# A change to a kernel

A Trainium2 kernel in raw Bass. Each change is traced through the code before it is run; then its result is given, and at the end why.

## The inputs

From the reference program:

~~~python
D_MODEL = 1024
BATCH = 1
SEQ = 256
DEPTH = 2
N_META = 16
ATT_BLOCK = 128
ATT_HEADS = 16
ATT_HEAD_DIM = 64
DN_HEADS = 8
DN_HEAD_DIM = 128
DN_CONV = 4
DN_CHUNK = 64
FFN_DIM = 2816
FFN_CONV = 3
N_ATTN_LAYERS = (DEPTH + 1) // 2
N_DN_LAYERS = DEPTH // 2
ATT_HD = ATT_HEADS * ATT_HEAD_DIM
DN_HD = DN_HEADS * DN_HEAD_DIM
ATT_IN = 4 * ATT_HD + ATT_HEADS
DN_IN = 4 * DN_HD + 2 * DN_HEADS
EPS = 1e-6
NEG = -1e30
N_A = DEPTH // 2
N_B = DEPTH - N_A
H_A = 16
NOPE_A = 64
ROPE_A = 32
V_A = 64
Q_LORA = 768
KV_LORA = 256
WIDTH_A = H_A * V_A
QBLOCK = 128
H_B = 16
HD_B = 64
WIDTH_B = H_B * HD_B
MOBA_BLOCK = 256
MOBA_TOPK = 3
QCHUNK = 8
THETA = 10000.0
LN_EPS = 1e-5
RMS_EPS = 1e-6
ALPHA = (2 * DEPTH) ** 0.25
BETA = (8 * DEPTH) ** (-0.25)
_drawn_inputs = setup_inputs
def setup_inputs(seed=0):
    out = dict(first_inputs(seed))
    for name, value in second_inputs(seed + 1).items():
        if name != "x":
            out[name + "_2"] = value
    return out
def setup_inputs(seed=0):
    import zlib
    import numpy as np
    out = dict(_drawn_inputs(seed))
    spreads = {}
    factors = {'mla_q_norm_2': 8.0, 'mla_kv_norm_2': 8.0}
    for name, (base, spread) in spreads.items():
        noise = np.random.default_rng([zlib.crc32(name.encode()), seed]).standard_normal(out[name].shape)
        drawn = base * np.exp(spread * noise) if base else spread * noise
        out[name] = __import__('jax').numpy.asarray(drawn.astype(out[name].dtype))
    for name, factor in factors.items():
        out[name] = (out[name] * factor).astype(out[name].dtype)
    return out
~~~

## The kernel

This version passes the check below. Parts that the changes do not touch are left out, as marked.

~~~python
from contextlib import ExitStack
import numpy as np
import concourse.bass as bass
from concourse import mybir
F32 = mybir.dt.float32
F32R = mybir.dt.float32r
ALU = mybir.AluOpType
ACT = mybir.ActivationFunctionType
AX = mybir.AxisListType.X
P = 128
D = 1024
KT = D // P
META = 16
# ... lines 14 to 38 left out
def tables():
# ... lines 40 to 65 left out
    def causal(blocks):
        parts = []
        for q0, q1 in blocks:
            q = np.arange(q0, q0 + P)[:, None]
            k = np.arange(blocks[0][0], q1)[None, :]
            parts.append(np.where(k <= q, 0.0, NEG))
# ... lines 72 to 75 left out
    t["later"] = np.where(i >= j, 0.0, NEG)
# ... lines 77 to 98 left out
def table_columns():
    at, where = 0, {}
    for name, a in tables().items():
        where[name] = (a.shape[0], at, a.shape[1])
        at += a.shape[1]
    return where, at
# ... lines 105 to 108 left out
def param_columns():
    at, where = 0, {}
    for name, n in PARAMS:
        where[name] = (at, n)
        at += n
    return where, at
# ... lines 115 to 139 left out
        before = self.base + self.n
# ... lines 141 to 148 left out
def build(nc, x, table, params, rows, w, out):
# ... lines 150 to 152 left out
    with ctx:
# ... lines 154 to 157 left out
        banks = ctx.enter_context(nc.psum_tensor("banks", [P, 8, 512], F32))
        bank = [banks[:, i, :] for i in range(8)]
# ... lines 160 to 310 left out
        dn = {n: sem("dn_" + n) for n in (
# ... lines 312 to 314 left out
            "osq", "osum", "row_used", "oroot", "ohi", "olo", "oinv", "onorm", "ospread", "zero", "pads", "bgt_out", "eg", "ot", "block", "low", "v_last", "gates", "rows8", "unit", "from")}
# ... lines 316 to 346 left out
        def product(dst, q, w0, src, k, cols, first, last, m_cols=P):
# ... lines 348 to 391 left out
                    with sp.Fori(4, 7) as u:
                        load(u)
                    sp.wait_ge(ht_done, 4)
                    load_rows(h_flat, "ln_g2")
                    with sp.Fori(7, n) as u:
                        load(u)
                elif n > 1:
                    with sp.Fori(1, n) as u:
                        load(u)
            for i in range(4):
                t, n = divmod(i, 2)
                sp.wait_ge(fin_done, i + 1)
                sp.dma_start(out[:, t, n * HALF_D:(n + 1) * HALF_D], y_tm[:, t, n * HALF_D:(n + 1) * HALF_D]).then_inc(stored, 16)
            sp.wait_ge(stored, 4 * 16)
        FULL, TAIL, LAST = (0, T), (META - 4, T), (META, T)
        SPANS = {"pre0": FULL, "post0": FULL, "pre1": FULL, "post1": FULL, "pre2": FULL, "post2": TAIL, "pre3": TAIL}
        REDUCE = [(f"pre{i}", KT) if k % 2 == 0 else (f"post{i}", KT) for i in range(4) for k in (0, 1)][:-1]
        sq0, red_no, tot = {}, {}, 0
        for n_, (name, tiles) in enumerate(REDUCE):
            sq0[name], red_no[name] = tot, n_
            tot += tiles
        root_no = {n: i + 1 for i, (n, _) in enumerate(REDUCE)}
        def width(cols):
            return (cols[1] - cols[0]) // GROUPS
        def grouped(ap):
            return ap.rearrange("p (g t) -> p g t", g=GROUPS)
        def spread_of(cols):
            return banks[:, 4:8, SPREAD_AT:SPREAD_AT + width(cols)]
        def square(act, src, name, j, cols):
            n = sq0[name] + j
            wait(act, sq_used, n - SLOTS + 1)
            nc.scalar.activation(sq[:, n % SLOTS, cols[0]:cols[1]], src, ACT.Square).then_inc(sq_ready, 1)
        def sum_tile(pe, name, j, tiles, cols, static_j=None, where=7):
            n = sq0[name] + j
            pe.wait_ge(sq_ready, n + 1)
            sj = j if static_j is None else static_j
            first = static_j is None and j == 0
            last = static_j is None and j == tiles - 1
            home = sj % 2 if name in ("post0", "post1", "post2") else n % SLOTS
            n_t = width(cols)
            for g in range(GROUPS):
                at = cols[0] + g * n_t
                mm = nc.tensor.matmul(bank[where][ROW * g:ROW * (g + 1), 0:n_t], ones[:, 0:ROW], sq[:, home, at:at + n_t],
                                      start=first, stop=last)
            mm.then_inc(sq_used, 1)
        def spread_pe(pe, name):
            pe.wait_ge(inverse_done, root_no[name])
            n_t = SPANS[name][1] - SPANS[name][0]
            n_t //= GROUPS
            src = rstd
            for g in range(GROUPS):
                r = slice(ROW * g, ROW * (g + 1))
                mm = nc.tensor.matmul(bank[4 + g][:, SPREAD_AT:SPREAD_AT + n_t], ones[r, :], src[r, 0:n_t], start=True, stop=True)
            mm.then_inc(spread_done, 1)
        def prime(act, name):
            n = PRIMES.index(name)
            wait(act, primed, n)
            nc.scalar.activation(prime_out[:], eps["rms"], ACT.Sqrt).then_inc(primed, 1)
        PRIMES = ["pre0", "post0", "post1", "post2", "post3", "ln1", "ln2"]
        def rms_root(act, name, count, cols, dst, where=7, e="rms_row"):
            act.wait_ge(sq_used, sq0[name] + dict(REDUCE)[name])
            n_t = width(cols)
            nc.scalar.activation(dst[:, 0:n_t], bank[where][:, 0:n_t], ACT.Sqrt,
                                 bias=eps[e], scale=float(ROW * ROW) / count).then_inc(root_done, 1)
        def invert_root(dve, name, cols, src, dst):
            dve.wait_ge(root_done, root_no[name])
            nc.vector.reciprocal(dst[:, 0:width(cols)], src[:, 0:width(cols)]).then_inc(inverse_done, 1)
            dve.wait_ge(spread_done, root_no[name])
        def pre_norm_act(act, name, cols, h_base, between=None):
            for j in range(KT):
                if h_base is None:
                    if j % (KT // 2) == 0:
                        act.wait_ge(tokens_in[j // (KT // 2)], 16)
                else:
                    act.wait_ge(h_ready, h_base + j + 1)
                square(act, h[:, j, cols[0]:cols[1]], name, j, cols)
            if between:
                between()
            rms_root(act, name, D, cols, root, where=3)
            x_split_act(act, m, cols, KT * int(name[3]), (xt_ready, KT * int(name[3])))
# ... lines 472 to 480 stand in the diff
                nc.scalar.activation(x_hi[:, j, cols[0]:cols[1]], src[:, j, cols[0]:cols[1]], ACT.Copy).then_inc(xh_ready, 1)
        def x_split_dve(dve, src, cols, base, j):
            dve.wait_ge(xh_ready, base + j + 1)
            nc.vector.tensor_tensor(x_lo[:, j, cols[0]:cols[1]], src[:, j, cols[0]:cols[1]],
                                    x_hi[:, j, cols[0]:cols[1]].bitcast(F32), ALU.subtract).then_inc(x_ready, 1)
        def pre_norm_dve(dve, st, name, gain, cols):
            invert_root(dve, name, cols, root, rstd)
            base = KT * int(name[3])
            for j in range(KT + 1):
                if j < KT:
                    nc.vector.scalar_tensor_tensor(grouped(m[:, j, cols[0]:cols[1]]), grouped(h[:, j, cols[0]:cols[1]]),
                                                   gain[:, j:j + 1], spread_of(cols), ALU.mult, ALU.mult).then_inc(xt_ready, 1)
                if j:
                    x_split_dve(dve, m, cols, base, j - 1)
        def post_norm_dve(dve, st, name, gain, cols):
            invert_root(dve, name, cols, root, rstd)
            c0, c1 = cols
            marks = []
            for j in range(KT + 2):
                if j < KT:
                    marks.append(st(nc.vector.scalar_tensor_tensor(
                        grouped(m[:, j, c0:c1]), grouped(m[:, j, c0:c1]), gain[:, j:j + 1], spread_of(cols), ALU.mult, ALU.mult)))
                if 2 <= j < KT + 2:
                    st.settle(marks[j - 2])
                    nc.vector.tensor_tensor(h[:, j - 2, c0:c1], h[:, j - 2, c0:c1], m[:, j - 2, c0:c1],
                                            ALU.add).then_inc(h_ready, 1)
        def out_part(pe, wname, norm, src, cols, first_wait, j, ks):
            c0, c1 = cols
            if ks[0] == 0:
                if j >= 4:
                    pe.wait_ge(sq_ready, sq0[norm] + j - 3)
                weights_here(pe, wname, j // 4, j % 4)
            for k in ks:
                if j == 0 and first_wait:
                    first_wait(pe, k)
                mm = product(bank[j % 4][:, c0:c1], j % 4, k * P, src, k, cols, k == 0, k == KT - 1)
            if ks[-1] == KT - 1:
                mm.then_inc(chunk_used, 1)
        def tail_pe(pe):
            g, cols = PAIRS, FULL
            def o_wait(pe_, k):
                pe_.wait_ge(o_ready, k + 1)
            def part(j, k0, k1):
                out_part(pe, "w_attn_out", "post0", o_op, cols, o_wait, j, range(k0, k1))
            def add(j):
                sum_tile(pe, "post0", j, KT, cols)
            last = KT - 1
            pe.wait_ge(q_ready, g)
            part(0, 0, 4)
            pe_scores(pe, 0, PAIRS - 1)
            part(0, 4, last)
            part(1, 0, last)
            pe.wait_ge(v_ready, g)
            part(2, 0, 4)
            pe_transposes(pe, 0, PAIRS - 1)
            part(2, 4, last)
            pe_outputs(pe, 0, PAIRS - 1)
            pe.wait_ge(gate_ready, g)
            part(3, 0, 4)
            for j in range(3):
                part(j, last, KT)
            part(3, 4, KT)
            add(0)
            part(4, 0, KT)
            add(1)
            add(2)
            part(5, 0, KT)
            add(3)
            add(4)
            part(6, 0, KT)
            add(5)
            part(7, 0, KT)
            add(6)
            add(7)
        def down_pe(pe):
            wname, norm, (c0, c1) = "w_down0", "post1", FULL
            def tile(j, jr):
                if jr >= 2 or not isinstance(j, int):
                    pe.wait_ge(sq_ready, sq0[norm] + j - 1)
                k = 0
                for q in range(4):
                    weights_here(pe, wname, j, q)
                    for t_ in range(chunk_width(wname, q) // P):
                        if isinstance(j, int) and j == 0:
                            pe.wait_ge(hid_ready, k + 1)
                        mm = product(bank[4 + jr % 2][:, c0:c1], q, t_ * P, hid_op, k, FULL, k == 0, k == FT - 1)
                        k += 1
                    mm.then_inc(chunk_used, 1)
            def add(j, static=None):
                sum_tile(pe, norm, j, KT, FULL, static_j=static)
# ... lines 571 to 809 left out
        X_BASE = {"pre0": 0, "pre1": 8, "pre2": 16, "pre3": 24}
        def small_pe(pe, name, dst, width):
            for q in range(4):
                weights_here(pe, name, 0, q)
                for t_ in range(2):
                    k = 2 * q + t_
                    pe.wait_ge(x_ready, {"w_forget": X_BASE["pre0"], "w_beta_a": X_BASE["pre2"]}[name] + k + 1)
# ... lines 817 to 1273 left out
        O_SPREAD = [(0, 0)] + [(4, n * width(TAIL)) for n in range(DNH - 1)]
# ... lines 1275 to 1278 left out
        def dn_pe(pe):
# ... lines 1280 to 1285 left out
            def head_sum(d, which):
                pos = d + DNH * which
                pe.wait_ge(dn["sq"], 2 * d + which + 1)
                n_t = width(FULL)
# ... lines 1290 to 1347 left out
            def prepare(h):
# ... lines 1349 to 1353 left out
                if h == DNH - 1:
                    keep_clock(6)
# ... lines 1356 to 1387 left out
            keep_clock(8)
# ... lines 1389 to 1396 left out
            keep_clock(12, 3)
# ... lines 1398 to 1440 left out
                    src = d_in if n < DNH else d_tr
                    mm = nc.tensor.transpose(bank[4 + n % 2][0:C, cc], src[:, n % DNH, cc], ident[0:C, 0:C])
                mm.then_inc(dn["t"], 1)
            for n in range(TURN_FIRST):
                turn(n)
            for n in range(DNH, LEVELS * DNH + 4):
                if n < LEVELS * DNH:
                    x_of(n)
                if n >= LEVELS * DNH and n - 2 < LEVELS * DNH:
                    pe.wait_ge(dn["d_in"], (LEVELS - 1) * DNH)
                    keep_clock(4, 4)
                if DNH <= n - 2 < LEVELS * DNH:
                    update(n - 2)
                if TURN_FIRST + n - DNH < DNH:
                    turn(TURN_FIRST + n - DNH)
                if DNH <= n - 3 < (LEVELS - 1) * DNH:
                    turn(n - 3)
                if turn_at(n) is not None:
                    turn_values(turn_at(n))
                elif n < 3 * DNH:
                    turned = sum(turn_at(k) is not None for k in range(n))
                    wait(pe, dn["vt_out"], turned - 1)
                    keep_clock(1, 6 + turned % 2)
            keep_clock(7, 4)
            def squares(hd):
                pe.wait_ge(dn["osq"], hd + 1)
                if hd == 0:
                    pe.wait_ge(dn["s_new"], 2 * DNH)
                n_t = width(TAIL)
                for g in range(GROUPS):
                    at = TAIL[0] + g * n_t
                    mm = nc.tensor.matmul(bank[6][ROW * g:ROW * (g + 1), 0:n_t], tb("two_of")[:, ROW - hd:2 * ROW - hd],
                                          sq[:, hd % 2, at:at + n_t], start=hd == 0, stop=hd == DNH - 1)
                mm.then_inc(dn["osum"], 1)
            for c in range(NC):
                cc = slice(c * C, (c + 1) * C)
                def first_half(hd):
                    g = c * DNH + hd
                    if c:
                        pe.wait_ge(dn["s_new"], g - DNH + 1)
                        wait(pe, dn["r"], g - 1 - DNH)
                        nc.tensor.matmul(bank[hd % 2][0:C, 0:P], kn_all[:, hd, cc], s_t[:, hd, :], start=True,
                                         stop=True).then_inc(dn["ks"], 1)
                def second_half(hd):
                    g = c * DNH + hd
                    if c:
                        pe.wait_ge(dn["r"], g + 1 - DNH)
                        rhs = r_st[:, hd % 2, :]
                    else:
                        rhs = vb_all[:, hd, 0, :]
                        if hd == 0:
                            pe.wait_ge(dn["d"], LEVELS * DNH)
                            pe.wait_ge(dn["vt_out"], DNH)
                    wait(pe, dn["u_out"], g - 1)
                    nc.tensor.matmul(bank[2 + hd % 2][0:C, 0:P], d_tr[:, hd, cc], rhs, start=True, stop=True).then_inc(dn["u"], 1)
                def third(hd):
                    g = c * DNH + hd
                    pe.wait_ge(dn["u_out"], g + 1)
                    wait(pe, dn["o_out"], g - 1)
                    if c:
                        nc.tensor.matmul(bank[4 + hd % 2][:, 0:C], s_t[:, hd, :], qd_all[:, hd, cc], start=True, stop=False)
                    nc.tensor.matmul(bank[4 + hd % 2][:, 0:C], u_st[:, hd % 2, :], qk_all[:, hd, cc], start=c == 0,
                                     stop=True).then_inc(dn["o"], 1)
                    if c < NC - 1:
                        wait(pe, dn["s_new"], g - 1)
                        nc.tensor.matmul(bank[6 + hd % 2][:, 0:P], kd_all[:, hd, c, :], u_st[:, hd % 2, :], start=True,
                                         stop=True).then_inc(dn["s_up"], 1)
                for hd in range(DNH + (2 if c < NC - 1 else 4)):
                    if hd < DNH:
                        first_half(hd)
                    if 0 <= hd - 1 < DNH:
                        second_half(hd - 1)
                    if 0 <= hd - 2 < DNH:
                        third(hd - 2)
                    if c == NC - 1 and hd >= 4:
                        squares(hd - 4)
            def spread_o(hd):
                n_t, (b0, at) = width(TAIL), O_SPREAD[hd]
                for g in range(GROUPS):
                    r = slice(ROW * g, ROW * (g + 1))
# ... lines 1521 to 1530 stand in the diff
                    out_part(pe, "w_dn_out", "post2", o_op, TAIL, None, j, [k])
            pe.wait_ge(dn["olo"], KT)
            for j in range(4):
                out_part(pe, "w_dn_out", "post2", o_op, TAIL, None, j, [KT - 2, KT - 1])
            def add(j):
                sum_tile(pe, "post2", j, KT, TAIL)
            add(0)
            out_part(pe, "w_dn_out", "post2", o_op, TAIL, None, 4, range(KT))
            add(1)
            add(2)
            out_part(pe, "w_dn_out", "post2", o_op, TAIL, None, 5, range(KT))
            add(3)
            add(4)
            out_part(pe, "w_dn_out", "post2", o_op, TAIL, None, 6, range(KT))
            add(5)
            out_part(pe, "w_dn_out", "post2", o_op, TAIL, None, 7, range(KT))
            add(6)
            add(7)
        def dn_conv_w(d, which, tap):
            cw = pr("dn_conv").rearrange("p (h a t) -> p h a t", h=DNH, a=3)
            return cw[:, d, which, tap:tap + 1]
        def dn_act(act, st):
            bb = slice(32, 40)
            small_splits(act, split_hi, "w_beta_a")
            act.wait_ge(chunk_used, chunk("w_beta_a", 0, 3) + 1)
            act.wait_ge(dn["zero"], 1)
            nc.scalar.activation(bg[0:8, PAD:TP], bank[3][0:8, 0:T], ACT.Copy).then_inc(dn["raw"], 1)
            def tap(d, which, dst):
                act.wait_ge(chunk_used, chunk("w_dn", d, which) + 1)
                nc.scalar.activation(dst[:, d, PAD:TP], dn_bank(d, which)[:, 0:T], ACT.Copy,
                                     scale=dn_conv_w(d, which, 3)).then_inc(dn["tap"], 1)
            def silu_sq(d, which, y, s):
                act.wait_ge(dn["conv"], 3 * d + which + 1)
                st(nc.scalar.activation(y[:, d, PAD:TP], y[:, d, PAD:TP], ACT.Silu))
                st.settle()
                wait(act, dn["ssq"], 2 * (d - 1) + which + 1)
                nc.scalar.activation(s[:, 0:T], y[:, d, PAD:TP], ACT.Square).then_inc(dn["sq"], 1)
            def project(d):
                last = d == DNH - 1
                tap(d, 0, qd_all)
                split_after(act, split_hi, "w_dn", d, 0)
                if d == DNH - 2:
                    gate_columns()
                tap(d, 1, kn_all)
                silu_sq(d, 0, qd_all, q_sq)
                split_after(act, split_hi, "w_dn", d, 1)
                if last:
                    silu_sq(d, 1, kn_all, k_sq)
                    st(nc.scalar.activation(prime_out[:], eps["rms"], ACT.Sqrt))
                    tap(d, 2, v_all)
                    norm_root()
                    exp_gates()
                    act.wait_ge(chunk_used, chunk("w_dn", d, 3) + 1)
                    decays(0)
                    nc.scalar.activation(o_gate[:, d, :], bank[3][:, 0:T], ACT.Copy).then_inc(dn["gate"], 1)
                    return
                tap(d, 2, v_all)
                silu_sq(d, 1, kn_all, k_sq)
                split_after(act, split_hi, "w_dn", d, 2)
                act.wait_ge(dn["conv"], 3 * d + 3)
                st(nc.scalar.activation(v_all[:, d, PAD:TP], v_all[:, d, PAD:TP], ACT.Silu))
                act.wait_ge(chunk_used, chunk("w_dn", d, 3) + 1)
                nc.scalar.activation(o_gate[:, d, :], bank[3][:, 0:T], ACT.Silu).then_inc(dn["gate"], 1)
                split_after(act, split_hi, "w_dn", d, 3)
            def norm_root():
                act.wait_ge(dn["ssq"], 2 * DNH)
                n_t = width(FULL)
                nc.scalar.activation(root[:, 0:n_t], bank[7][:, 0:n_t], ACT.Sqrt, bias=eps["rms"]).then_inc(dn["root"], 1)
            def gate_columns():
                act.wait_ge(dn["bgt"], 1)
                nc.scalar.activation(bg_t[:], bank[3][0:C, 0:NC * 64], ACT.Copy).then_inc(dn["bgt_out"], 1)
            def exp_gates():
                act.wait_ge(dn["bgt_out"], 1)
                nc.scalar.activation(eg_t[:], bg_t[:, :, 32:40], ACT.Exp).then_inc(dn["eg"], 1)
            def last_silus():
                act.wait_ge(dn["conv"], 3 * DNH)
                d = DNH - 1
                act.wait_ge(dn["tap"], 3 * DNH)
                nc.scalar.activation(v_all[:, d, PAD:TP], v_all[:, d, PAD:TP], ACT.Silu).then_inc(dn["v_last"], 1)
                act.wait_ge(dn["gate"], DNH)
# ... lines 1611 to 1673 left out
            for c in range(NC):
                for hd in range(DNH + (1 if c < NC - 1 else 2)):
# ... lines 1676 to 1688 left out
                    if c == NC - 1 and hd >= 2:
                        act.wait_ge(dn["o_out"], 2 * DNH + hd - 1)
                        wait(act, dn["osum"], hd - 3)
                        nc.scalar.activation(sq[:, hd % 2, TAIL[0]:T], o_raw[:, hd - 2, PAD + TAIL[0]:TP],
                                             ACT.Square).then_inc(dn["osq"], 1)
            act.wait_ge(dn["osum"], DNH)
            nc.scalar.activation(root[:, 0:width(TAIL)], bank[6][:, 0:width(TAIL)], ACT.Sqrt, bias=eps["rms"],
                                 scale=1.0 / P).then_inc(dn["oroot"], 1)
            for hd in range(DNH):
                act.wait_ge(dn["onorm"], hd + 1)
                nc.scalar.activation(o_hi[:, hd, TAIL[0]:T], o_gate[:, hd, TAIL[0]:T], ACT.Copy).then_inc(dn["ohi"], 1)
            out_act(act, "w_dn_out", "post2", TAIL)
        def dn_dve(dve, st):
# ... lines 1702 to 1755 left out
            def inverses():
                n_t = width(FULL)
# ... lines 1758 to 1849 left out
            for c in range(NC):
# ... lines 1851 to 1865 left out
                def gated(hd):
                    dve.wait_ge(dn["o_out"], 2 * DNH + hd + 1)
                    dve.wait_ge(dn["gates"], 1)
                    nc.vector.tensor_tensor(o_gate[:, hd, TAIL[0]:T], o_raw[:, hd, PAD + TAIL[0]:TP], o_gate[:, hd, TAIL[0]:T],
# ... lines 1870 to 1880 left out
            n_t = width(TAIL)
            nc.vector.reciprocal(rstd[:, 0:n_t], root[:, 0:n_t]).then_inc(dn["oinv"], 1)
            dve.wait_ge(dn["ot"], DNH)
            for hd in range(DNH + 1):
                if hd < DNH:
                    dve.wait_ge(dn["ospread"], DNH if hd else 1)
                    b0, at = O_SPREAD[hd]
                    o_cols = grouped(o_gate[:, hd, TAIL[0]:T])
                    nc.vector.scalar_tensor_tensor(o_cols, o_cols, pr("o_gain"), banks[:, b0:b0 + 4, at:at + n_t],
                                                   ALU.mult, ALU.mult).then_inc(dn["onorm"], 1)
                if hd:
                    dve.wait_ge(dn["ohi"], hd)
                    nc.vector.tensor_tensor(o_lo[:, hd - 1, TAIL[0]:T], o_gate[:, hd - 1, TAIL[0]:T],
                                            o_hi[:, hd - 1, TAIL[0]:T].bitcast(F32), ALU.subtract).then_inc(dn["olo"], 1)
# ... lines 1895 to 2307 left out
        def ln_dve(dve, st):
            def shift(t):
                nc.vector.scalar_tensor_tensor(nmr[:, t:t + 1], mv[:, 0, t, 0:1], -1.0, rinv[:, 2, t, 0:1], ALU.mult,
                                               ALU.mult).then_inc(nm_done, 1)
            def full(t, n):
                dve.wait_ge(xtr_done, 4 * LN1 + 2 * t + n + 1)
                for i in range(4):
                    k = 4 * n + i
                    ins = nc.vector.tensor_scalar(x_f[:, k, P * t:P * (t + 1)], bank[LN_BANK[t][n]][:, i * P:(i + 1) * P],
                                                  pr("ln_g")[:, k:k + 1], pr("ln_b")[:, k:k + 1], ALU.mult, ALU.add)
                ins.then_inc(xf_done, 1)
            def low(t, n):
                dve.wait_ge(xmh_done, 4 * LN1 + 2 * t + n + 1)
                nc.vector.tensor_tensor(x_lo[:, 4 * n:4 * n + 4, tok(t)], x_f[:, 4 * n:4 * n + 4, P * t:P * (t + 1)],
                                        x_hi[:, 4 * n:4 * n + 4, tok(t)].bitcast(F32), ALU.subtract).then_inc(xm_ready, 1)
            def next_split(k):
                split_after(dve, split_lo, "w_mla_out", k, 0)
            def value_split(k):
                split_after(dve, split_lo, "w_moba_v", k, 0)
            ln_statistics(dve, st, 0, 0, 0)
            ln_statistics(dve, st, 0, 0, 1)
            ln_inverse(dve, st, 0, 0)
            shift(0)
            full(0, 0)
            next_split(4)
            low(0, 0)
            ln_statistics(dve, st, 0, 1, 0)
            next_split(5)
            ln_statistics(dve, st, 0, 1, 1)
            next_split(6)
            full(0, 1)
            ln_inverse(dve, st, 0, 1)
            shift(1)
            low(0, 1)
            next_split(7)
            full(1, 0)
            low(1, 0)
            full(1, 1)
            low(1, 1)
            for k in range(8):
                value_split(k)
        def residual_pool(pool):
            pool.wait_ge(rows_in["ln_g1"], 16)
            pool.wait_ge(z_done, 4)
            for t in range(2):
                for n in range(2):
                    pool.wait_ge(xt_done, 4 * LN1 + 2 * t + n + 1)
                    nc.gpsimd.tensor_tensor(h_tm[:, t, half_n(n)], y_tm[:, t, half_n(n)], m_flat[:, half_n(n)],
                                            ALU.mult).then_inc(pool_step, 1)
            for t in range(2):
                for n in range(2):
                    pool.wait_ge(pool_step, 2 * t + n + 1)
                    nc.gpsimd.tensor_tensor(h_tm[:, t, half_n(n)], h_tm[:, t, half_n(n)],
                                            m_flat[:, D + HALF_D * n:D + HALF_D * (n + 1)], ALU.add).then_inc(res_done, 1)
        def final_act(act):
            ln_root(act, 1, 0)
            ln_root(act, 1, 1)
        def final_dve(dve, st):
            dve.wait_ge(rows_in["ln_g2"], 16)
            for t in range(2):
                for n in range(2):
                    ln_statistics(dve, st, 1, t, n)
                dve.wait_ge(mv_done, 2 + t + 1)
                for n in range(2):
                    st(nc.vector.scalar_tensor_tensor(y_tm[:, t, half_n(n)], y_tm[:, t, half_n(n)], mv[:, 1, t, 0:1],
                                                      h_flat[:, half_n(n)], ALU.subtract, ALU.mult))
                ln_inverse(dve, st, 1, t)
                for n in range(2):
                    nc.vector.scalar_tensor_tensor(y_tm[:, t, half_n(n)], y_tm[:, t, half_n(n)], rinv[:, 3, t, 0:1],
                                                   h_flat[:, D + HALF_D * n:D + HALF_D * (n + 1)], ALU.mult, ALU.add).then_inc(fin_done, 1)
        gains = {"pre0": pr("mix_pre")[:, 0:KT], "post0": pr("mix_post")[:, 0:KT],
                 "pre1": pr("ffn_pre")[:, 0:KT], "post1": pr("ffn_post"),
                 "pre2": pr("mix_pre")[:, KT:], "post2": pr("mix_post")[:, KT:],
                 "pre3": pr("ffn_pre")[:, KT:]}
        @block.tensor
        def _(pe):
            pe.wait_ge(s_in, 32)
            sums_pe(pe, "pre0", KT, FULL)
            spread_pe(pe, "pre0")
            pe.wait_ge(ones_ready, 2)
# ... lines 2388 to 2415 stand in the diff
            ffn_pe(pe, 1, lambda: residual_turn_pe(pe))
            down_tm_pe(pe)
            latent_pe(pe)
            late_attention_pe(pe, 1)
            late_tail_pe(pe, 1)
            values_pe(pe)
            late_attention_pe(pe, 2)
            late_tail_pe(pe, 2)
        @block.scalar
        def _(act):
            st = Steps(act, act_step)
            def constants_and_first_weight():
                act.wait_ge(s_in, 32)
                nc.scalar.activation(ones_r, ones, ACT.Copy).then_inc(ones_ready, 1)
                nc.scalar.activation(sum_gc_r, tb("sum_gc"), ACT.Copy).then_inc(ones_ready, 1)
                prime(act, "pre0")
                for q in range(4):
                    split_hi(act, "w_forget", 0, q)
            pre_norm_act(act, "pre0", FULL, None, constants_and_first_weight)
            small_splits(act, split_hi, "w_forget")
            act.wait_ge(chunk_used, chunk("w_forget", 0, 3) + 1)
            nc.scalar.activation(sp_c[0:16], bank[3][0:16, 0:T], ACT.Identity, bias=pr("b_forget")[0:16]).then_inc(z_known, 1)
            act.wait_ge(z_known, 1)
            st(nc.scalar.activation(sp_a[0:16], sp_c[0:16], ACT.Abs))
            st.settle()
            st(nc.scalar.activation(sp_b[0:16], sp_a[0:16], ACT.Exp, scale=-1.0))
            st.settle()
            nc.scalar.activation(sp_a[0:16], sp_b[0:16], ACT.Ln, bias=ones[0:16, 0:1]).then_inc(ln_done, 1)
            attention_act(act, st, 0)
            out_act(act, "w_attn_out", "post0", FULL)
            pre_norm_act(act, "pre1", FULL, 0)
            ffn_act(act, st, 0)
            out_act(act, "w_down0", "post1", FULL)
            pre_norm_act(act, "pre2", FULL, 8)
            dn_act(act, st)
            pre_norm_act(act, "pre3", TAIL, 16)
            ffn_act(act, st, 1, lambda: residual_turn_act(act))
            down_tm_act(act)
            latent_act(act)
            attention_act(act, st, 1)
            ln_act(act)
            attention_act(act, st, 2)
            final_act(act)
        @block.vector
        def _(dve):
            st = Steps(dve, dve_step)
            st(nc.vector.memset(one_row[:], 1.0))
            st(nc.vector.memset(rs[:], 1.0))
            st(nc.vector.memset(mx[:], 0.0))
            st.settle()
            dve.wait_ge(s_in, 32)
            for q in range(4):
                split_lo(dve, "w_forget", 0, q)
            pre_norm_dve(dve, st, "pre0", gains["pre0"], FULL)
            small_splits(dve, split_lo, "w_forget")
            attention_dve(dve, st, 0)
            out_dve(dve, "w_attn_out")
            dve.wait_ge(m_ready, KT)
            post_norm_dve(dve, st, "post0", gains["post0"], FULL)
            dve.wait_ge(h_ready, 8)
            pre_norm_dve(dve, st, "pre1", gains["pre1"], FULL)
            ffn_dve(dve, st, 0)
            out_dve(dve, "w_down0")
            dve.wait_ge(m_ready, 2 * KT)
            post_norm_dve(dve, st, "post1", gains["post1"], FULL)
            dve.wait_ge(h_ready, 16)
            pre_norm_dve(dve, st, "pre2", gains["pre2"], FULL)
            dn_dve(dve, st)
            dve.wait_ge(m_ready, 3 * KT)
            post_norm_dve(dve, st, "post2", gains["post2"], TAIL)
            dve.wait_ge(h_ready, 24)
            pre_norm_dve(dve, st, "pre3", gains["pre3"], TAIL)
            ffn_dve(dve, st, 1)
            down_tm_dve(dve, st)
            latent_dve(dve, st)
            st(nc.vector.memset(rs[:], 1.0))
            st(nc.vector.memset(mx[:], 0.0))
            st.settle()
            attention_dve(dve, st, 1)
            ln_dve(dve, st)
# ... lines 2496 to 2512 left out
def lay_out(inp):
# ... lines 2514 to 2552 left out
    where, width = param_columns()
    par = np.zeros((P, width), f32)
    def put(name, a, r0=0):
        at, n = where[name]
# ... lines 2557 to 2559 left out
    for name, src in (("mix_pre", "norm_mix_pre"), ("mix_post", "norm_mix_post"), ("ffn_pre", "norm_ffn_pre"),
                      ("ffn_post", "norm_ffn_post"), ("ln_g", "ln_g_2"), ("ln_b", "ln_b_2")):
        n = where[name][1] // KT
# ... lines 2563 to 2604 left out
~~~

## The check

Each version is built for the chip and then run in the instruction-level simulator with its race detector on. The run must end, and the outputs must be finite and agree with the reference within bounds. A version can fail by a data race, a semaphore race, a deadlock, NaN or inf, wrong values, a read of memory that it has not written, or a refusal by the build. The simulator fills memory that was never written with NaN and refuses most reads of bytes that still belong to an earlier tile.

## Change 1, to the kernel above

~~~diff
--- before.py
+++ after.py
@@ -472,9 +472,10 @@
         def keep_clock(count, at=0):
             for _ in range(count):
                 nc.tensor.matmul(bank[at][:, 0:2 * P], ones_r, fixed_r[:, 0:2 * P], start=True, stop=True)
-        def sums_pe(pe, name, tiles, cols, where=3):
+        def sums_pe(pe, name, tiles, cols, where=3, fill=0):
             for j in range(tiles):
                 sum_tile(pe, name, j, tiles, cols, where=where)
+                keep_clock(fill)
         def x_split_act(act, src, cols, base, ready):
             for j in range(KT):
                 act.wait_ge(ready[0], ready[1] + j + 1)
@@ -1521,10 +1522,11 @@
                     mm = nc.tensor.matmul(bank[b0 + g][:, at:at + n_t], tb("row_to")[r, hd * P:(hd + 1) * P], rstd[r, 0:n_t],
                                           start=True, stop=True)
                 mm.then_inc(dn["ospread"], 1)
-            keep_clock(8)
+            keep_clock(16)
             pe.wait_ge(dn["oinv"], 1)
             for hd in range(DNH):
                 spread_o(hd)
+            keep_clock(8, 5)
             for k in range(KT - 2):
                 pe.wait_ge(dn["olo"], k + 1)
                 for j in range(4):
@@ -2388,28 +2390,28 @@
             small_pe(pe, "w_forget", bank[3][:, 0:T], 16)
             attention_pe(pe)
             tail_pe(pe)
-            keep_clock(8)
+            keep_clock(14)
             spread_pe(pe, "post0")
             keep_clock(18)
-            sums_pe(pe, "pre1", KT, FULL)
+            sums_pe(pe, "pre1", KT, FULL, fill=3)
             keep_clock(8)
             spread_pe(pe, "pre1")
             keep_clock(8)
             ffn_pe(pe, 0)
             down_pe(pe)
-            keep_clock(8)
+            keep_clock(14)
             spread_pe(pe, "post1")
             keep_clock(18)
-            sums_pe(pe, "pre2", KT, FULL)
+            sums_pe(pe, "pre2", KT, FULL, fill=3)
             keep_clock(8)
             spread_pe(pe, "pre2")
             keep_clock(8)
             pe.wait_ge(tables_in, 16)
             dn_pe(pe)
-            keep_clock(8)
+            keep_clock(14)
             spread_pe(pe, "post2")
             keep_clock(18)
-            sums_pe(pe, "pre3", KT, TAIL)
+            sums_pe(pe, "pre3", KT, TAIL, fill=3)
             keep_clock(8)
             spread_pe(pe, "pre3")
             keep_clock(8)
~~~

### Trace

1. The diff, hunk by hunk.
 - Hunk 1: `sums_pe` gains `fill=0` and calls `keep_clock(fill)` after each `sum_tile`. That writes `bank[0][:, 0:256]`.
 - Hunk 2, in `dn_pe`: `keep_clock(8)` becomes `keep_clock(16)` before the wait on `dn["oinv"]` (bank 0, columns 0:256). A new `keep_clock(8, 5)` after the `spread_o` loop writes `bank[5][:, 0:256]`.
 - Hunk 3: three `keep_clock(8)` before `spread_pe` of `post0`, `post1` and `post2` become 14 (bank 0). `sums_pe` for `pre1`, `pre2` and `pre3` gets `fill=3` (bank 0). The `pre0` call keeps `fill=0`.

2. Are the operands of the added matmuls legal? `keep_clock` uses `bank[at][:, 0:2 * P]`, `ones_r` and `fixed_r[:, 0:2 * P]`, with `start=True, stop=True`. The output is 256 fp32 columns, 1024 bytes of a 2 KiB bank. No new name and no new shape appears. `ones_r` is written under `ones_ready`, and the tensor block has `pe.wait_ge(ones_ready, 2)` after the `pre0` sums. With `fill=0`, `range(0)` issues nothing before that wait. This closes.

3. Does `fill=3` disturb the `pre1` sums? `sum_tile` is called with `where=3`, so its accumulation over j = 0..7 lives in bank 3, with `start=first` at j = 0 and `stop=last` at j = 7. Between trips the filler writes bank 0 only. A `start` clears written-bits in its own bank, so bank 3 keeps its bits. Trip 0: sum into bank 3, `sq_used` +1, three writes to bank 0. Trip 4 is the same. At trip 7, `sq_used` reaches the value that `rms_root` waits for, and ACT reads `bank[3]` while PE writes bank 0. The banks differ.

4. Does someone else use bank 0 in that stretch? `keep_clock(18)` precedes the sums and `keep_clock(8)` follows them, both on bank 0. Between them the printed users are the bank 3 sums, ACT's Square from `h`, and post-norm DVE reads of `spread_of(cols)` in banks 4:8. None touches bank 0, so the fillers add writes only inside a window in which PE already owns that bank. The same holds for `pre2` and `pre3`.

5. Do 14 instead of 8 before `spread_pe` matter? Bank 0 was last an output bank of `out_part` for j = 0 and 4 in `post0` and `post2`. `add(4)` waits for `sq_ready` of tile 4, but the ACT lines that read the bank out are left out. The first of the 8 old matmuls already writes the same columns from the same point, and the next six lengthen that write while `spread_pe` still waits on `inverse_done`, whose chain runs through all the sums. The extra trips meet no new reader among the printed lines.

6. `keep_clock(16)` in `dn_pe`: after the last `squares(7)`, PE fills bank 0 and then `pe.wait_ge(dn["oinv"], 1)`. `spread_o(0)` writes banks 0..3 at column 0 later, on the same queue; matmuls start and complete in program order per the Trainium skill's TensorE page. DVE reads bank 0 only after `dn["ospread"]` is 1. The filler is finished by then.

7. Where do the spreads live when `keep_clock(8, 5)` runs? `TAIL` is `(META - 4, T)` = (12, T). With 256 tokens and 16 meta columns T is 272, so TAIL is 260 columns; four groups (the DVE slice `b0:b0 + 4` has four banks) give `width(TAIL)` = 65. `O_SPREAD` is `[(0, 0)]` followed by `(4, n * 65)` for n = 0..6. So head 1 sits in banks 4..7 at columns 0:65, head 2 at 65:130, head 3 at 130:195, head 4 at 195:260, and head 7 at 390:455.

8. `spread_o(hd)` writes `bank[b0 + g][:, at:at + n_t]`. For g = 1 and heads 1..7 this is bank 5. Then `keep_clock(8, 5)` writes `bank[5][:, 0:256]`, which covers the g = 1 spread of heads 1, 2 and 3 in full, and columns 195:256 of head 4.

9. Has DVE read these before the overwrite, by some wait? The reader is `nc.vector.scalar_tensor_tensor(o_cols, o_cols, pr("o_gain"), banks[:, b0:b0 + 4, at:at + n_t], ...)`, preceded by `dve.wait_ge(dn["ospread"], DNH if hd else 1)`. For hd = 1 the count must be 8, which comes only when the last matmul of `spread_o(7)` completes. On PE the next instruction after that one is the first of `keep_clock(8, 5)`. The printed lines give it no wait: the next one is `pe.wait_ge(dn["olo"], k + 1)`, which comes after the filler. So DVE can start reading bank 5 for heads 1..4 only once PE is already free to write it.

10. Is there any order the other way, making the overwrite harmless? DVE does not signal PE before the filler; `onorm` goes to ACT and `olo` is waited for later. The read and the write touch the same bytes with nothing between them, and also the same bank from two engines, which the skill's PSUM page calls a collision error on the hardware. If PE runs first, heads 1 to 4 get column sums of `fixed_r` in place of the inverse root, giving wrong values too.

11. Other columns: heads 5..7 at 260:455 of bank 5 lie outside 0:256, yet share the bank, so a concurrent read still meets the bank rule. Head 0 in banks 0..3 is untouched. `out_part` for j = 0..3 then uses banks 0..3 after `olo`, unaffected by the filler. No semaphore count is altered by any hunk, so neither a hang nor a semaphore race arises.

12. Weighing: the bank 0 fillers close. The unordered PE write of bank 5 against DVE's reads is present on every schedule, since both become ready at the completion of `spread_o(7)`. Wrong values would follow, but the race detector should meet the access pair first. The forecast is a data race in bank 5.

Verdict before the run: it fails with a data race (chance of passing: 3 in 100).

### Result

The version failed with a data race.

~~~text
PsumBankConflict: PSUM bank conflict (core 0): DVE READ(banks) and the earlier PE WRITE(banks) both use PSUM bank 5, partitions 0-31, and nothing orders them: the earlier instruction is PE instruction #4894 and engine DVE is only synchronized with PE instructions through #4886.
Prior Instruction I-4713 :  PE Matmult out=[dt.float32@banks_set+2560:[[4096, 128], [1, 256]]] in=[dt.float32r@fixed_r_set:[[256, 128], [1, 256]], dt.float32r@fixed_r_set:[[256, 128], [1, 128]]] start_tensor_calc=True stop_tensor_calc=True tile_size=(128, 128) tile_position=(0, 0) 
Current Instruction I-11947 : DVE TensorScalarPtr wait:S[dn_ospread]>=8 out=[dt.float32@m_set+284:[[2176, 128], [1, 260]]] in=[dt.float32@m_set+284:[[2176, 128], [1, 260]], dt.float32@par_set+61:[[438, 128], [1, 1]], dt.float32@banks_set+2048:[[4096, 128], [512, 4], [1, 65]]] op0=AluOpType.mult reverse0=False op1=AluOpType.mult reverse1=False apply_transpose=False is_tensor_scalar_addr=False is_scalar_tensor_tensor=True is_tensor_tensor_scan=False negate_second_output=False  update:S[dn_onorm]++1
~~~

## Trying a fix

Step 9 found it: PE #4887 to #4894 are `keep_clock(8, 5)`, I-11947 is head 1's read, ordered only through #4886. Every bank holds a spread, so the filler must follow a read; `onorm` at 1 frees bank 0 earliest, whereas banks 4 to 7 need 8.

~~~diff
--- before.py
+++ after.py
@@ -1527,5 +1527,6 @@
             for hd in range(DNH):
                 spread_o(hd)
-            keep_clock(8, 5)
+            pe.wait_ge(dn["onorm"], 1)
+            keep_clock(8)
             for k in range(KT - 2):
                 pe.wait_ge(dn["olo"], k + 1)
~~~

Head 0's read of banks 0 to 3 ends before `onorm` reaches 1, and heads 1 to 7 read banks 4 to 7 only. `out_part` starts bank 0 anew later on the same queue. The wait cannot deadlock, since DVE needs only `ospread` at 1 for head 0, and later `onorm` increments follow the counted one on DVE. The remaining risk is a hidden conflict of the longer bank 0 fillers with left-out readers, which is small. Chance of passing: 92 in 100.

The patched version passed the check.

The run confirms that bank 0 behind `pe.wait_ge(dn["onorm"], 1)` is ordered in the simulator; the patched version was not run on a chip. This cures the fault. All eight filler matmuls stay, but they can no longer overlap head 0's normalisation. The forecast's "DVE needs only `ospread` at 1 for head 0" is false: `dve.wait_ge(dn["ot"], DNH)` also stands before that loop. The run ended, so neither wait deadlocks.

## Why change 1 failed

The rule that decides the case is that two engines using one PSUM bank and quadrant must be ordered; the message states it, and the Trainium skill's PSUM page gives it by bank and quadrant, not by address.

Before the change, the PE instruction after the spreads was `pe.wait_ge(dn["olo"], k + 1)`, and the `out_part` calls behind it wrote banks 0..3, whose spread DVE had read by then. The sums in bank 7 came only after `olo` at 8, when all the spreads had been read. A chip could be harmed too: the same page describes a collision error with wrong data, and the overwrite could also replace the spreads (not run).

The trace in hindsight. The forecast of the trace was right, and step 9 decided it.

Step 10's "DVE does not signal PE before the filler" is too wide: `oinv` is such a signal, but it comes before the spreads and orders none of these reads. Recounted: T = 272 is confirmed by the row of 2176 = 8 × 272, TAIL is 260 columns, the width is 65, head 4 sits at 195:260 and head 7 at 390:455.

The result settles that bank 5 is the conflicting bank. Step 11's point that heads 5..7 share the bank outside columns 0:256 was not reached in the run. The wrong values of step 10 were not run. Step 5 rested partly on left-out ACT lines; that the patched version passes with the longer bank 0 fillers supports it, though no run tested those hunks alone.

To carry over. When filler matmuls are added after a group of PSUM writes, list which banks and quadrants another engine still has to read or write. Check that PE waits for those accesses, or that they wait for a filler which leaves the bytes they need alone, or that none of them is in a bank and quadrant that the filler writes.
